# A change to a kernel

A Trainium2 kernel in Tile. Each change is traced through the code before it is run; then its result is given, and at the end why.

## The inputs

From the reference program:

~~~python
D_MODEL = 2048
BATCH = 1
SEQ = 512
DEPTH = 1
HEAD_DIM = 128
D_ATTN = D_MODEL // 2
N_ATTN_HEADS = D_ATTN // HEAD_DIM
D_GMLP = D_MODEL - D_ATTN
N_GMLP_HEADS = D_GMLP // HEAD_DIM
D_MIX = D_ATTN + D_GMLP
CHUNK = 128
Q_BLOCK = 128
D_FF = 4 * D_MODEL
D_IN_PROJ = 3 * D_ATTN + N_ATTN_HEADS + 2 * D_GMLP
EPS = 1e-6
kernel_name = "hymba_fox_gmlp_hybrid_block"
_first_inputs = setup_inputs
_narrow_inputs = setup_inputs
~~~

The reference program's inputs, by name, type and shape:

~~~text
x: float32 [1, 512, 2048]
norm_mix_g: float32 [1, 2048]
w_in: float32 [1, 2048, 5128]
b_f: float32 [1, 8]
gmlp_ln_g: float32 [1, 1024]
gmlp_ln_b: float32 [1, 1024]
w_s: float32 [1, 8, 128, 128]
b_s: float32 [1, 8, 128]
attn_out_g: float32 [1, 1024]
gmlp_out_g: float32 [1, 1024]
w_out: float32 [1, 2048, 2048]
norm_ffn_g: float32 [1, 2048]
w_ff1: float32 [1, 2048, 8192]
w_ff2: float32 [1, 8192, 2048]
norm_final_g: float32 [2048]
~~~

## The kernel

This version passes the check below.

~~~python
import math
import concourse.bass as bass
from concourse import mybir
from concourse.masks import make_identity
from concourse._compat import with_exitstack
F32 = mybir.dt.float32
F32R = mybir.dt.float32r
BF16 = mybir.dt.bfloat16
AF = mybir.ActivationFunctionType
ALU = mybir.AluOpType
AX = mybir.AxisListType
PE = mybir.EngineType.PE
P = 128
D = 2048
S = 512
NT = S // P
KT = D // P
DA = 1024
H = 8
DFF = 8192
NU = DFF // 512
EPS = 1e-6
GELU_C = math.sqrt(2.0 / math.pi)
GELU_B = 0.044715
MASKED = -1.0e30
G_MIX, G_OUT, G_FFN, B_S, B_F = 0, 16, 32, 48, 56
AHEAD = 3
@with_exitstack
def hybrid_block(ctx, tc, xT, win, wf_in, wout, w1, w2, cols_in, ln_in, ws_in, gf_in, out):
    nc = tc.nc
    const = ctx.enter_context(tc.tile_pool(name="const", bufs=1))
    xs_pool = ctx.enter_context(tc.tile_pool(name="xs_pool", bufs=32))
    raw_pool = ctx.enter_context(tc.tile_pool(name="raw_pool", bufs=4))
    w_pool = ctx.enter_context(tc.tile_pool(name="w_pool", bufs=4))
    s8_pool = ctx.enter_context(tc.tile_pool(name="s8_pool", bufs=10))
    t2_pool = ctx.enter_context(tc.tile_pool(name="t2_pool", bufs=8))
    sm = ctx.enter_context(tc.tile_pool(name="sm", bufs=4))
    ps_mm = ctx.enter_context(tc.tile_pool(name="ps_mm", bufs=6, space=bass.MemoryType.PSUM))
    ps_ax = ctx.enter_context(tc.tile_pool(name="ps_ax", bufs=1, space=bass.MemoryType.PSUM))
    ctx.enter_context(tc.manual_schedule(engines={PE}))
    def s8(name, dtype=F32):
        return s8_pool.tile([P, 4, 512], dtype, tag="s8", name=name)
    def t2(name, dtype=F32):
        return t2_pool.tile([P, 512], dtype, tag="t2", name=name)
    def mm(name):
        return ps_mm.tile([P, 512], F32, tag="mm", name=name)
    def ax(name, which=0):
        return ps_ax.tile([P, 512], F32, tag=f"ax{which}", name=name)
    def f(ap):
        return ap.bitcast(F32)
    warm = t2("warm").bitcast(BF16)[:, 0:512]
    nc.vector.memset(warm, 0.0)
    nc.scalar.copy(sm.tile([P, 1], F32, tag="r", name="act_warm"), warm[:, 0:1])
    ident = const.tile([P, P], F32, name="ident")
    make_identity(nc, ident)
    ident_r = const.tile([P, P], F32R, name="ident_r")
    nc.vector.tensor_copy(ident_r, ident)
    ones_r = const.tile([P, P], F32R, name="ones_r")
    nc.gpsimd.memset(f(ones_r), 1.0)
    neg_half = const.tile([P, 1], F32, name="neg_half")
    nc.gpsimd.memset(neg_half, -0.5)
    one_col = const.tile([P, 1], F32, name="one_col")
    nc.gpsimd.memset(one_col, 1.0)
    mask = const.tile([P, P], F32, name="mask")
    nc.gpsimd.memset(mask, 0.0)
    nc.gpsimd.affine_select(out=mask, in_=mask, pattern=[[-1, P]], compare_op=ALU.is_ge,
                            fill=MASKED, base=0, channel_multiplier=1)
    cols = const.tile([P, 57], F32, name="cols")
    pwarm = ax("pwarm")
    for _ in range(12):
        nc.tensor.matmul(pwarm, lhsT=warm[:, 0:P], rhs=warm, start=True, stop=True)
    xh = [xs_pool.tile([P, 512], F32R, tag="xs", name=f"xh{k}") for k in range(KT)]
    xl = [xs_pool.tile([P, 512], F32R, tag="xs", name=f"xl{k}") for k in range(KT)]
    ss1 = const.tile([P, 512], F32, tag="ssum", name="ss1")
    xr = [s8(f"xr{c}") for c in range(4)]
    nc.scalar.dma_start(out=cols, in_=cols_in)
    def load_x(k, n, eng=None):
        (eng or nc.sync).dma_start(out=xr[k // 4][:, k % 4:k % 4 + n, :], in_=xT[k:k + n].rearrange("k p c -> p k c"))
    def split_x(k):
        t = xr[k // 4][:, k % 4, :]
        nc.scalar.copy(xh[k], t)
        nc.vector.tensor_tensor(xl[k], t, f(xh[k]), ALU.subtract)
    def square_x(k):
        t = xr[k // 4][:, k % 4, :]
        if k == 0:
            nc.scalar.activation(ss1, t, AF.Square)
        else:
            nc.scalar.activation(t, t, AF.Square)
            nc.gpsimd.tensor_tensor(ss1, ss1, t, ALU.add)
    def inv_root(dst, src, n, m, eps=EPS):
        nc.vector.tensor_scalar(dst, src, 1.0 / n, eps, ALU.mult, ALU.add)
        nc.gpsimd.tensor_tensor(dst, dst, neg_half[:, 0:1].broadcast_to([P, m]), ALU.pow)
    def sum_inv_root(r, ss, n, name):
        pr = ax(f"pr_{name}", 1)
        for tb in range(NT):
            nc.tensor.matmul(pr[:, tb:tb + 1], lhsT=ss[:, tb * P:(tb + 1) * P], rhs=one_col,
                             start=True, stop=True)
        inv_root(r, pr[:, 0:NT], n, NT)
    def spread_parts(r, name):
        dg, dh, dl = t2(f"dg_{name}"), t2(f"dh_{name}", F32R), t2(f"dl_{name}", F32R)
        for tb in range(NT):
            nc.vector.tensor_scalar(dg[:, tb * P:(tb + 1) * P], ident, r[:, tb:tb + 1], None, ALU.mult)
        nc.scalar.copy(dh, dg)
        nc.vector.tensor_tensor(dl, dg, f(dh), ALU.subtract)
        return dh, dl
    def spread(dst, dh, dl, name):
        pb = ax(f"pb_{name}", 1)
        nc.tensor.matmul(pb, lhsT=ones_r, rhs=dh, start=True, stop=False)
        nc.tensor.matmul(pb, lhsT=ones_r, rhs=dl, start=False, stop=True)
        nc.vector.tensor_copy(dst, pb)
    def mm3(ps, ah, al, bh, bl, start, stop):
        nc.tensor.matmul(ps, lhsT=ah, rhs=bh, start=start, stop=False)
        nc.tensor.matmul(ps, lhsT=ah, rhs=bl, start=False, stop=False)
        nc.tensor.matmul(ps, lhsT=al, rhs=bh, start=False, stop=stop)
    def split_w(raw, gcol, name, pool, tags):
        wh = pool.tile([P, 512], F32R, tag=tags[0], name=f"wh_{name}")
        wl = pool.tile([P, 512], F32R, tag=tags[1], name=f"wl_{name}")
        if gcol is None:
            nc.scalar.copy(wh, raw)
            nc.vector.tensor_tensor(wl, raw, f(wh), ALU.subtract)
        else:
            g = cols[:, gcol:gcol + 1]
            nc.scalar.activation(wh, raw, AF.Copy, scale=g)
            nc.vector.scalar_tensor_tensor(wl, raw, g, f(wh), ALU.mult, ALU.subtract)
        return wh, wl
    def load_pair(src, name, parts=1):
        raw = raw_pool.tile([P, 2, 512], F32, tag="raw", name=f"raw_{name}")
        flat = raw.rearrange("p a b -> p (a b)")
        for i in range(parts):
            c = slice(i * 1024 // parts, (i + 1) * 1024 // parts)
            nc.sync.dma_start(out=flat[:, c], in_=src[:, c])
        return raw
    units = []
    def unit(name, src, piece, nk, gcol, act, feature_major, done, pre=None, split=None, post=None):
        units.append(dict(name=name, src=src, piece=piece, nk=nk, gcol=gcol, act=act,
                          feature_major=feature_major, done=done, pre=pre, split=split,
                          post=post))
    tasks = []
    def start_task(gen, wait=1):
        tasks.append([wait, gen])
    def tick():
        for t in list(tasks):
            t[0] -= 1
            if t[0] <= 0:
                try:
                    t[0] = next(t[1])
                except StopIteration:
                    tasks.remove(t)
    def run_units():
        steps = [(u, k) for u in units for k in range(u["nk"])]
        ready, raws = {}, {}
        def prepare(i):
            u, k = steps[i]
            if u["pre"]:
                u["pre"](k)
            if k % 2 == 0:
                raws[0] = load_pair(u["src"][u["piece"] + k // 2], f"{u['name']}_{k}", 2 if u["pre"] and i == 0 else 1)
            if u["split"]:
                u["split"](k)
            ready[i] = split_w(raws[0][:, k % 2, :], None if u["gcol"] is None else u["gcol"] + k,
                               f"{u['name']}_{k}", w_pool, ("wh", "wl"))
            if u["post"]:
                u["post"](k)
        n = 0
        for i, (u, k) in enumerate(steps):
            while n < len(steps) and n <= i + AHEAD:
                prepare(n)
                n += 1
            if k == 0:
                u["ps"] = [mm(f"ps_{u['name']}_{m}") for m in range(4)]
            wh, wl = ready.pop(i)
            ah, al = u["act"](k)
            for m in range(4):
                c = slice(m * P, (m + 1) * P)
                first, last = k == 0, k == u["nk"] - 1
                if u["feature_major"]:
                    mm3(u["ps"][m], wh[:, c], wl[:, c], ah, al, first, last)
                else:
                    mm3(u["ps"][m], ah[:, c], al[:, c], wh, wl, first, last)
            if k == u["nk"] - 1:
                u["done"](u["ps"])
            tick()
        units.clear()
    def xact(k):
        return xh[k], xl[k]
    r1 = const.tile([P, NT], F32, name="r1")
    rB = const.tile([P, 512], F32, tag="rB", name="rB")
    def norm1_task():
        sum_inv_root(r1, ss1, D, "mix")
        parts = spread_parts(r1, "mix")
        yield 2
        spread(rB, *parts, "mix")
    v_half = {}
    def v_done(half):
        def done(ps):
            vh, vl = s8(f"vh{half}", F32R), s8(f"vl{half}", F32R)
            for tb in range(NT):
                r = r1[:, tb:tb + 1]
                nc.scalar.activation(vh[:, tb, :], ps[tb], AF.Copy, scale=r)
                nc.vector.scalar_tensor_tensor(vl[:, tb, :], ps[tb], r, f(vh[:, tb, :]), ALU.mult, ALU.subtract)
            v_half[half] = (vh, vl)
            if half == 0:
                gates()
        return done
    nFr = const.tile([P, 512], F32R, tag="nF", name="nFr")
    nFq = const.tile([P, NT, H], F32, name="nFq")
    gate = {}
    def gates_load():
        wf = t2("wf")[:, 0:P].rearrange("p (k c) -> p k c", c=H)
        nc.sync.dma_start(out=wf, in_=wf_in)
        gate["wf"], gate["wf2"] = wf, s8("wf2", F32R)
        nc.gpsimd.memset(gate["wf2"].bitcast(F32), 0.0)
        nc.gpsimd.memset(nFr.bitcast(F32), 0.0)
    def gates_prepare():
        wf_g = t2("wf_g")[:, 0:P].rearrange("p (k c) -> p k c", c=H)
        nc.vector.tensor_tensor(wf_g, gate["wf"], cols[:, 0:KT].unsqueeze(2).broadcast_to([P, KT, H]), ALU.mult)
        wf2_v = gate["wf2"].rearrange("p a b -> p (a b)").rearrange("p (k c) -> p k c", c=P)
        nc.scalar.copy(wf2_v[:, :, 0:H], wf_g)
        nc.vector.tensor_tensor(wf2_v[:, :, 32:32 + H], wf_g, f(wf2_v[:, :, 0:H]), ALU.subtract)
        gate["w"] = wf2_v
    def gates():
        pz = ax("pz")
        for k in range(KT):
            nc.tensor.matmul(pz, lhsT=gate["w"][:, k, :], rhs=xh[k], start=(k == 0), stop=False)
            nc.tensor.matmul(pz, lhsT=gate["w"][:, k, :], rhs=xl[k], start=False, stop=(k == KT - 1))
        start_task(gates_task(pz))
    def gates_task(pz):
        zf = t2("zf")
        nc.vector.tensor_copy(zf, pz)
        dup = t2("dup")[:, 0:P]
        nc.gpsimd.memset(dup, 0.0)
        for a in (0, 32):
            nc.vector.tensor_copy(dup[0:64, a:a + H], ident[0:64, 0:H])
            nc.vector.tensor_tensor(dup[0:64, a:a + H], dup[0:64, a:a + H], ident[0:64, 32:32 + H], ALU.add)
        yield 3
        pz2 = ax("pz2", 1)
        nc.tensor.matmul(pz2, lhsT=dup, rhs=zf, start=True, stop=True)
        z = t2("z")
        nc.vector.tensor_tensor(z, pz2, rB, ALU.mult)
        nc.vector.tensor_scalar(z, z, cols[:, B_F:B_F + 1], None, ALU.add)
        nlf, e = t2("nlf"), t2("e")
        nc.vector.tensor_scalar(nlf, z, 0.0, None, ALU.min)
        nc.vector.scalar_tensor_tensor(e, nlf, 2.0, z, ALU.mult, ALU.subtract)
        nc.scalar.activation(e, e, AF.Exp)
        nc.scalar.activation(e, e, AF.Ln, bias=one_col)
        nc.vector.tensor_tensor(nlf, e, nlf, ALU.subtract)
        nF, zero = t2("nF"), t2("zero")
        nc.gpsimd.memset(zero, 0.0)
        nc.vector.tensor_tensor_scan(nF, nlf, zero, 0.0, ALU.add, ALU.add)
        nFh = t2("nFh", F32R)
        nc.scalar.copy(nFh[0:64], nF[0:64])
        nc.scalar.copy(nFr[0:H], nF[0:H])
        nc.vector.tensor_tensor(nFr[32:32 + H], nF[32:32 + H], f(nFh[32:32 + H]), ALU.subtract)
        yield 4
        pF = ax("pF", 1)
        for tb in range(NT):
            nc.tensor.transpose(pF[:, tb * P:(tb + 1) * P], nF[:, tb * P:(tb + 1) * P], ident)
        nc.vector.tensor_copy(nFq, pF.rearrange("p (t c) -> p t c", t=NT)[:, :, 0:H])
    qk = {}
    attnT = {}
    rA = const.tile([P, 512], F32, tag="nF", name="rA")
    attn_h, attn_l = [None] * 2, [None] * 2
    def qk_done(u):
        def done(ps):
            qkh, qkl = s8(f"qkh{u}", F32R), s8(f"qkl{u}", F32R)
            for m in range(4):
                t = t2(f"qkt{u}_{m}")
                nc.vector.scalar_tensor_tensor(t, ps[m], 1.0 / math.sqrt(128.0) if m < 2 else 1.0, rB,
                                               ALU.mult, ALU.mult)
                nc.scalar.copy(qkh[:, m, :], t)
                nc.vector.tensor_tensor(qkl[:, m, :], t, f(qkh[:, m, :]), ALU.subtract)
            qk[u] = (qkh, qkl)
            heads.append(2 * u)
            heads.append(2 * u + 1)
        return done
    heads = []
    def attention_task():
        for h in range(H):
            while not heads:
                yield 1
            heads.pop(0)
            start_task(head_task(h), 2)
            yield 8
    def head_task(h):
        i = h % 2
        hc = slice((h % 4) * P, (h % 4 + 1) * P)
        qkh, qkl = qk[h // 2]
        sel = sm.tile([P, P], F32R, tag="sel", name=f"sel{h}", bufs=2)
        nc.vector.tensor_tensor(sel, ident[:, h:h + 1].broadcast_to([P, P]),
                                ident[:, 32 + h:33 + h].broadcast_to([P, P]), ALU.add)
        pB = ax(f"pB{h}", 1)
        nc.tensor.matmul(pB, lhsT=sel, rhs=nFr, start=True, stop=True)
        nFk, nFm = t2(f"nFk{h}"), t2(f"nFm{h}")
        nc.scalar.copy(nFk, pB)
        nc.vector.tensor_tensor(nFm.rearrange("p (t c) -> p t c", c=P), pB.rearrange("p (t c) -> p t c", c=P),
                                mask.unsqueeze(1).broadcast_to([P, NT, P]), ALU.add)
        p = {}
        def scores(qb):
            n = (qb + 1) * P
            q = slice(qb * P, n)
            pS = ax(f"pS{h}_{qb}")
            mm3(pS[:, 0:n], qkh[:, i, q], qkl[:, i, q], qkh[:, 2 + i, 0:n], qkl[:, 2 + i, 0:n], True, True)
            p[qb] = t2(f"p{h}_{qb}")
            mx = sm.tile([P, 2], F32, tag="mx", name=f"mx{h}_{qb}")
            m = mx[:, 0:1]
            if qb:
                nc.vector.tensor_tensor_reduce(p[qb][:, 0:qb * P], pS[:, 0:qb * P], nFk[:, 0:qb * P], 1.0, -3.0e38,
                                               ALU.add, ALU.max, accum_out=m)
            nc.vector.tensor_tensor_reduce(p[qb][:, q], pS[:, q], nFm[:, q], 1.0, m if qb else -3.0e38,
                                           ALU.add, ALU.max, accum_out=mx[:, 1:2])
            nFc = nFq[:, qb, h:h + 1]
            nc.vector.tensor_scalar(m, mx[:, 1:2], nFc, None, ALU.subtract)
            nc.vector.tensor_scalar(m, m, -1.0, nFc, ALU.mult, ALU.subtract)
            rs = sm.tile([P, 1], F32, tag="rs", name=f"rs{h}_{qb}")
            nc.scalar.activation(p[qb][:, 0:n], p[qb][:, 0:n], AF.Exp, bias=m, accum_out=rs)
            nc.vector.reciprocal(rs, rs)
            nc.vector.tensor_scalar(p[qb][:, 0:n], p[qb][:, 0:n], rs, None, ALU.mult)
        def transposes(qb):
            q = slice(qb * P, (qb + 1) * P)
            pT = ax(f"pT{h}_{qb}", 1)
            for kb in range(qb + 1):
                nc.tensor.transpose(pT[:, kb * P:(kb + 1) * P], p[qb][:, kb * P:(kb + 1) * P], ident)
            pTv = pT.rearrange("p (k c) -> p k c", c=P)[:, 0:qb + 1, :]
            nc.scalar.copy(pth[:, 0:qb + 1, q], pTv)
            nc.vector.tensor_tensor(ptl[:, 0:qb + 1, q], pTv, f(pth[:, 0:qb + 1, q]), ALU.subtract)
        scores(0)
        yield 1
        scores(1)
        yield 1
        scores(2)
        yield 1
        pth, ptl = s8(f"pth{h}", F32R), s8(f"ptl{h}", F32R)
        transposes(0)
        scores(3)
        yield 1
        transposes(1)
        yield 1
        transposes(2)
        yield 1
        transposes(3)
        yield 3
        vh, vl = v_half[h // 4]
        pO = ax(f"pO{h}", 1)
        for kb in range(NT):
            c = slice(kb * P, S)
            mm3(pO[:, c], vh[:, kb, hc], vl[:, kb, hc], pth[:, kb, c], ptl[:, kb, c], kb == 0, kb == NT - 1)
        if h % 4 == 0:
            attnT[h // 4] = s8(f"attnT{h // 4}")
        a = attnT[h // 4][:, h % 4, :]
        nc.scalar.copy(a, pO)
        if h == 0:
            attnT["ss"] = const.tile([P, 512], F32, tag="ssum", name="ssa")
            nc.gpsimd.tensor_tensor(attnT["ss"], a, a, ALU.mult)
        else:
            sq = t2(f"sqa{h}")
            nc.gpsimd.tensor_tensor(sq, a, a, ALU.mult)
            nc.gpsimd.tensor_tensor(attnT["ss"], attnT["ss"], sq, ALU.add)
        if h == H - 1:
            yield 3
            r = sm.tile([P, NT], F32, tag="rt", name="rt_attn")
            sum_inv_root(r, attnT["ss"], DA, "attn")
            parts = spread_parts(r, "attn")
            yield 5
            spread(rA, *parts, "attn")
    def attn_split_task():
        for c in range(2):
            attn_h[c], attn_l[c] = s8(f"ah{c}", F32R), s8(f"al{c}", F32R)
            for j in range(4):
                nc.scalar.copy(attn_h[c][:, j, :], attnT[c][:, j, :])
                nc.vector.tensor_tensor(attn_l[c][:, j, :], attnT[c][:, j, :], f(attn_h[c][:, j, :]), ALU.subtract)
                yield 1
    def gelu_take(ps, dst):
        for tb in range(NT):
            nc.scalar.activation(dst[:, tb, :], ps[tb], AF.Copy, scale=r1[:, tb:tb + 1])
    def gelu_twice(z, name):
        w = t2(f"w{name}")
        nc.scalar.activation(w, z, AF.Square)
        nc.vector.scalar_tensor_tensor(w, w, 1.0 / GELU_B, z, ALU.add, ALU.mult)
        nc.scalar.activation(w, w, AF.Tanh, scale=GELU_C * GELU_B)
        nc.vector.scalar_tensor_tensor(z, w, 1.0, z, ALU.add, ALU.mult)
    gv, gvh, gvl = {}, {}, {}
    bn = const.tile([P, NT, 2, 6], F32, name="bn")
    mv = const.tile([P, NT, 2], F32, name="mv")
    rstd = const.tile([P, NT], F32, name="rstd")
    gate_w = {}
    def spatial_weight(h):
        ws = sm.tile([P, P], F32, tag="sel", name=f"ws{h}", bufs=2)
        wsh = sm.tile([P, P], F32R, tag="wsh", name=f"wsh{h}", bufs=2)
        wsl = sm.tile([P, P], F32R, tag="wsl", name=f"wsl{h}", bufs=2)
        nc.gpsimd.dma_start(out=ws, in_=ws_in[h])
        nc.gpsimd.affine_select(out=ws, in_=ws, pattern=[[1, P]], compare_op=ALU.is_ge,
                                fill=0.0, base=0, channel_multiplier=-1)
        nc.scalar.copy(wsh, ws)
        nc.vector.tensor_tensor(wsl, ws, f(wsh), ALU.subtract)
        gate_w[h] = wsh, wsl
    def zv_done(c):
        def done(ps):
            gv[c] = s8(f"gv{c}")
            gelu_take(ps, gv[c])
            start_task(zv_task(c))
        return done
    def zv_task(c):
        if c == 0:
            gate_w["ln"] = s8("ln")
            nc.scalar.dma_start(out=gate_w["ln"], in_=ln_in.broadcast_to([P, 4, 512]))
        for tb in range(NT):
            gelu_twice(gv[c][:, tb, :], f"zv{c}_{tb}")
            nc.vector.bn_stats(bn[:, tb, c, :], gv[c][:, tb, :])
            yield 1
        if c == 0:
            return
        ln = gate_w["ln"]
        for tb in range(NT):
            nc.vector.bn_aggr(mv[:, tb, :], bn[:, tb, :, :].rearrange("p a b -> p (a b)"))
        inv_root(rstd.unsqueeze(2), mv[:, :, 1:2], 1.0, NT, 4.0 * EPS)
        yield 1
        for cc in range(2):
            gvh[cc], gvl[cc] = s8(f"gvh{cc}", F32R), s8(f"gvl{cc}", F32R)
            for tb in range(NT):
                g = gv[cc][:, tb, :]
                nc.vector.scalar_tensor_tensor(g, g, mv[:, tb, 0:1], ln[:, cc, :], ALU.subtract, ALU.mult)
                nc.vector.scalar_tensor_tensor(g, g, rstd[:, tb:tb + 1], ln[:, 2 + cc, :], ALU.mult, ALU.add)
                nc.scalar.copy(gvh[cc][:, tb, :], g)
                nc.vector.tensor_tensor(gvl[cc][:, tb, :], g, f(gvh[cc][:, tb, :]), ALU.subtract)
                yield 1
    ssg = const.tile([P, NT, 2], F32, name="ssg")
    rg = const.tile([P, NT], F32, name="rg")
    rG = const.tile([P, 512], F32, tag="rB", name="rG")
    gm_h, gm_l = [None] * 2, [None] * 2
    def zu_done(c):
        def done(ps):
            u = s8(f"u{c}")
            gelu_take(ps, u)
            start_task(mix_task(c, u))
        return done
    def mix_task(c, u):
        def mix(j):
            h = 4 * c + j
            hc = slice(j * P, (j + 1) * P)
            pm = ax(f"pm{h}").rearrange("p (t c) -> p t c", c=P)
            wsh, wsl = gate_w[h]
            mm3(pm, wsh, wsl, gvh[c][:, :, hc], gvl[c][:, :, hc], True, True)
            nc.vector.scalar_tensor_tensor(u[:, :, hc], pm, cols[:, B_S + h:B_S + h + 1], u[:, :, hc],
                                           ALU.add, ALU.mult)
        def turn(j):
            if j == 0:
                gm_h[c], gm_l[c] = s8(f"gh{c}", F32R), s8(f"gl{c}", F32R)
            pg = ax(f"pg{c}_{j}", 1 - j % 2)
            for tb in range(NT):
                nc.tensor.transpose(pg[:, tb * P:(tb + 1) * P], u[:, tb, j * P:(j + 1) * P], ident)
            nc.scalar.copy(gm_h[c][:, j, :], pg)
            nc.vector.tensor_tensor(gm_l[c][:, j, :], pg, f(gm_h[c][:, j, :]), ALU.subtract)
        for tb in range(NT):
            gelu_twice(u[:, tb, :], f"zu{c}_{tb}")
            spatial_weight(4 * c + tb) if tb < 2 else None
            yield 1
        yield 2
        mix(0)
        spatial_weight(4 * c + 2)
        yield 1
        mix(1)
        spatial_weight(4 * c + 3)
        yield 2
        mix(2)
        yield 1
        mix(3)
        turn(0)
        if c == 0:
            start_task(attn_split_task())
        yield 2
        turn(1)
        yield 1
        turn(2)
        for tb in range(NT):
            nc.scalar.activation(t2(f"sqg{c}_{tb}"), u[:, tb, :], AF.Square, accum_out=ssg[:, tb, c:c + 1])
        if c == 1:
            nc.vector.tensor_reduce(rg, ssg, axis=AX.X, op=ALU.add)
            inv_root(rg, rg, DA, NT, 4.0 * EPS)
            parts = spread_parts(rg, "gm")
        yield 1
        turn(3)
        if c == 1:
            yield 4
            spread(rG, *parts, "gm")
    oa = {}
    ffn = {}
    rF = const.tile([P, 512], F32, tag="rB", name="rF")
    def a_done(c):
        def done(ps):
            oa[c] = s8(f"oa{c}")
            for m in range(4):
                o = oa[c][:, m, :]
                nc.vector.tensor_tensor(o, ps[m], rA, ALU.mult)
                nc.gpsimd.tensor_tensor(o, o, f(xh[4 * c + m]), ALU.add)
                nc.gpsimd.tensor_tensor(o, o, f(xl[4 * c + m]), ALU.add)
        return done
    def g_done(c):
        def done(ps):
            for m in range(4):
                k = 4 * c + m
                o = oa[c][:, m, :]
                t = t2(f"x2_{k}")
                nc.vector.tensor_tensor(t, ps[m], rG, ALU.mult)
                nc.vector.tensor_tensor(t, t, o, ALU.add)
                nc.scalar.copy(xh[k], t)
                nc.vector.tensor_tensor(xl[k], t, f(xh[k]), ALU.subtract)
                if k == 0:
                    ffn["ss"] = const.tile([P, 512], F32, tag="ssum", name="ssf")
                    nc.scalar.activation(ffn["ss"], t, AF.Square)
                else:
                    nc.scalar.activation(t, t, AF.Square)
                    nc.gpsimd.tensor_tensor(ffn["ss"], ffn["ss"], t, ALU.add)
            if c == 3:
                start_task(norm2_task(), 6)
                start_task(residual_task(), 2)
        return done
    def norm2_task():
        r = sm.tile([P, NT], F32, tag="rt", name="rt_ffn")
        sum_inv_root(r, ffn["ss"], D, "ffn")
        parts = spread_parts(r, "ffn")
        yield 4
        spread(rF, *parts, "ffn")
    acc = []
    def residual_task():
        for c in range(4):
            acc.append(s8(f"acc{c}"))
            for m in range(4):
                k = 4 * c + m
                px = ax(f"px{k}")
                for tb in range(NT):
                    tcols = slice(tb * P, (tb + 1) * P)
                    nc.tensor.matmul(px[:, tcols], lhsT=xh[k][:, tcols], rhs=ident_r, start=True, stop=False)
                    nc.tensor.matmul(px[:, tcols], lhsT=xl[k][:, tcols], rhs=ident_r, start=False, stop=True)
                nc.scalar.copy(acc[c][:, :, m * P:(m + 1) * P], px.rearrange("p (t c) -> p t c", c=P))
                yield 1
    sq2 = {}
    def f1_done(u):
        def done(ps):
            sh, sl = s8(f"sh{u}", F32R), s8(f"sl{u}", F32R)
            for m in range(4):
                a = t2(f"a{u}_{m}")
                nc.vector.scalar_tensor_tensor(a, ps[m], 0.0, rF, ALU.max, ALU.mult)
                nc.scalar.activation(a, a, AF.Square)
                nc.scalar.copy(sh[:, m, :], a)
                nc.vector.tensor_tensor(sl[:, m, :], a, f(sh[:, m, :]), ALU.subtract)
            sq2[u] = (sh, sl)
        return done
    def f2_done(fb):
        def done(ps):
            for tb in range(NT):
                a = acc[fb][:, tb, :]
                nc.vector.tensor_tensor(a, a, ps[tb], ALU.add)
        return done
    def s_act(u):
        return lambda k: (sq2[u][0][:, k, :], sq2[u][1][:, k, :])
    def last_unit():
        u = NU - 1
        sh, sl = sq2[u]
        gf = s8("gf")
        nc.scalar.dma_start(out=gf, in_=gf_in.broadcast_to([P, 4, 512]))
        for tb in range(NT):
            tcols = slice(tb * P, (tb + 1) * P)
            ps = [mm(f"psl_{tb}_{fb}") for fb in range(4)]
            ss = sm.tile([P, 4], F32, tag="ss", name=f"ss{tb}")
            r = sm.tile([P, 1], F32, tag="r", name=f"r{tb}")
            for fb in range(4):
                a = acc[fb][:, tb, :]
                for k in range(4):
                    wh, wl = last_w[fb, k]
                    mm3(ps[fb], sh[:, k, tcols], sl[:, k, tcols], wh, wl, k == 0, k == 3)
                nc.vector.tensor_tensor(a, a, ps[fb], ALU.add)
                nc.scalar.activation(t2(f"sql{tb}_{fb}"), a, AF.Square, accum_out=ss[:, fb:fb + 1])
                if fb < 3:
                    nc.gpsimd.tensor_tensor(a, a, gf[:, fb, :], ALU.mult)
            nc.vector.tensor_reduce(r, ss, axis=AX.X, op=ALU.add)
            inv_root(r, r, D, 1)
            for fb in (3, 0, 1, 2):
                a = acc[fb][:, tb, :]
                if fb == 3:
                    nc.vector.scalar_tensor_tensor(a, a, r, gf[:, fb, :], ALU.mult, ALU.mult)
                elif fb == 1:
                    nc.vector.tensor_scalar(a, a, r, None, ALU.mult)
                else:
                    nc.scalar.activation(a, a, AF.Copy, scale=r)
                nc.sync.dma_start(out=out[tb * P:(tb + 1) * P, fb * 512:(fb + 1) * 512], in_=a)
    last_w = {}
    def last_weights_task():
        for kp in range(2):
            for fb in range(4):
                raw = load_pair(w2[((NU - 1) * 4 + fb) * 2 + kp], f"last{fb}_{kp}")
                for kk in range(2):
                    last_w[fb, 2 * kp + kk] = split_w(raw[:, kk, :], None, f"last{fb}_{2 * kp + kk}",
                                                      xs_pool, ("xs", "xs"))
                yield 1
    def first_load(k):
        if k == 0:
            load_x(0, 1)
            load_x(1, 1, nc.scalar)
        elif k % 2 == 0:
            load_x(k, 2)
    def first_post(k):
        square_x(k)
        if k == 4:
            gates_load()
        if k == 12:
            gates_prepare()
        if k == KT - 1:
            start_task(norm1_task(), AHEAD)
    def in_unit(i, name, feature_major, done, *hooks):
        unit(name, win, 8 * i, KT, G_MIX, xact, feature_major, done, *hooks)
    in_unit(0, "v0", False, v_done(0), first_load, split_x, first_post)
    in_unit(1, "qk0", True, qk_done(0))
    in_unit(2, "qk1", True, qk_done(1))
    in_unit(3, "v1", False, v_done(1))
    in_unit(4, "qk2", True, qk_done(2))
    in_unit(5, "qk3", True, qk_done(3))
    in_unit(6, "zv0", False, zv_done(0))
    in_unit(7, "zv1", False, zv_done(1))
    in_unit(8, "zu0", False, zu_done(0))
    in_unit(9, "zu1", False, zu_done(1))
    def a_unit(c):
        unit(f"oa{c}", wout, 8 * c, 8, G_OUT,
             lambda k: (attn_h[k // 4][:, k % 4, :], attn_l[k // 4][:, k % 4, :]), True, a_done(c))
    def g_unit(c):
        unit(f"og{c}", wout, 8 * c + 4, 8, G_OUT + 8,
             lambda k: (gm_h[k // 4][:, k % 4, :], gm_l[k // 4][:, k % 4, :]), True, g_done(c))
    a_unit(0)
    a_unit(1)
    g_unit(0)
    g_unit(1)
    a_unit(2)
    g_unit(2)
    a_unit(3)
    g_unit(3)
    def f1_unit(u):
        unit(f"f{u}", w1, 8 * u, KT, G_FFN, xact, True, f1_done(u))
    def f2_unit(u):
        for fb in range(4):
            unit(f"g{u}_{fb}", w2, (4 * u + fb) * 2, 4, None, s_act(u), False, f2_done(fb))
    f1_unit(0)
    for u in range(1, NU):
        f1_unit(u)
        if u < NU - 1:
            f2_unit(u - 1)
    start_task(attention_task())
    run_units()
    start_task(last_weights_task())
    f2_unit(NU - 2)
    run_units()
    last_unit()
def _pieces(np, w):
    k, c = w.shape
    return w.reshape(k // 256, 2, P, c // 512, 512).transpose(3, 0, 2, 1, 4).reshape(-1, P, 1024)
def kernel(**inputs):
    import numpy as _np
    import concourse.bacc as _bacc
    import concourse.tile as _tile
    from concourse import mybir as _mybir
    from concourse.bass_utils import run_bass_kernel_spmd as _run
    a = {k: _np.asarray(v) for k, v in inputs.items()}
    w_in = a["w_in"][0]
    z0 = 3 * DA + H
    order = [w_in[:, 2 * DA:2 * DA + 512]]
    for u in range(4):
        if u == 2:
            order.append(w_in[:, 2 * DA + 512:3 * DA])
        order += [w_in[:, 256 * u:256 * (u + 1)], w_in[:, DA + 256 * u:DA + 256 * (u + 1)]]
    order += [w_in[:, z0 + DA:z0 + 2 * DA], w_in[:, z0:z0 + DA]]
    columns = [a["norm_mix_g"][0], a["attn_out_g"][0], a["gmlp_out_g"][0], a["norm_ffn_g"][0], a["b_s"][0].reshape(-1)]
    forget = _np.zeros((1, P), a["b_f"].dtype)
    forget[0, 0:H] = forget[0, 32:32 + H] = a["b_f"][0]
    laid = {
        "xT": a["x"][0].T.reshape(KT, P, S),
        "win": _pieces(_np, _np.concatenate(order, axis=1)),
        "wf": w_in[:, 3 * DA:z0].reshape(KT, P, H).transpose(1, 0, 2),
        "wout": _pieces(_np, a["w_out"][0]),
        "w1": _pieces(_np, a["w_ff1"][0]),
        "w2": a["w_ff2"][0].reshape(NU, 2, 2, P, 4, 512).transpose(0, 4, 1, 3, 2, 5).reshape(-1, P, 1024),
        "cols": _np.concatenate([_np.concatenate(columns).reshape(56, P), forget]).T,
        "ln": _np.concatenate([a["gmlp_ln_g"][0], a["gmlp_ln_b"][0]]).reshape(1, 4, 512),
        "ws": a["w_s"][0].transpose(0, 2, 1),
        "gf": a["norm_final_g"].reshape(1, 4, 512),
    }
    nc = _bacc.Bacc("TRN2", target_bir_lowering=False, num_devices=1)
    arrays, args = {}, []
    for name, v in laid.items():
        v = _np.ascontiguousarray(v)
        arrays[f"in_{name}_dram"] = v
        args.append(nc.dram_tensor(f"in_{name}_dram", v.shape, _mybir.dt.from_np(v.dtype), kind="ExternalInput").ap())
    args.append(nc.dram_tensor("out_0_dram", (S, D), F32, kind="ExternalOutput").ap())
    with _tile.TileContext(nc) as tc:
        hybrid_block(tc, *args)
    r = _run(nc, [arrays], core_ids=[0])
    return r.results[0]["out_0_dram"].reshape(1, S, D)
~~~

## The check

Each version is built for the chip and then run in the instruction-level simulator with its race detector on. The run must end, and the outputs must be finite and agree with the reference within bounds. A version can fail by a data race, a semaphore race, a deadlock, NaN or inf, wrong values, a read of memory that it has not written, or a refusal by the build. The simulator fills memory that was never written with NaN and refuses most reads of bytes that still belong to an earlier tile. Tile gives a tile its slot at its first write; tiles of one tag take their slots in the order in which the code first writes them, while other ready work may be reordered; a deadlock over slots is found when the kernel is built. The race detector takes semaphore waits and drains, with what follows from them, as order. Queue order serves between TensorE's matmuls and transposes, except in the row-tile case below; on another engine it does not order a compute instruction's write after an earlier compute instruction's read, whatever the distance. It also counts as data races, when nothing orders them, two engines on one PSUM bank and 32-partition quadrant, reads included; two matmuls from different row tiles of one tiling mode into one bank and quadrant; and two Pool instructions in which different Q7 cores both read or both write the same 16 partitions, the cores being counted from each operand's start partition. A wait on an engine's compute instruction covers its earlier compute instructions. Most reads of SBUF or PSUM bytes last written under another tensor's name are refused, padding included.

## Change 1, to the kernel above

~~~diff
--- before.py
+++ after.py
@@ -23,10 +23,10 @@
 GELU_C = math.sqrt(2.0 / math.pi)
 GELU_B = 0.044715
 MASKED = -1.0e30
-G_MIX, G_OUT, G_FFN, B_S, B_F = 0, 16, 32, 48, 56
+G_MIX, G_OUT, G_FFN, B_S, B_F, G_LAST = 0, 16, 32, 48, 56, 57
 AHEAD = 3
 @with_exitstack
-def hybrid_block(ctx, tc, xT, win, wf_in, wout, w1, w2, cols_in, ln_in, ws_in, gf_in, out):
+def hybrid_block(ctx, tc, xT, win, wf_in, wout, w1, w2, cols_in, ln_in, ws_in, out):
     nc = tc.nc
     const = ctx.enter_context(tc.tile_pool(name="const", bufs=1))
     xs_pool = ctx.enter_context(tc.tile_pool(name="xs_pool", bufs=32))
@@ -65,7 +65,7 @@
     nc.gpsimd.memset(mask, 0.0)
     nc.gpsimd.affine_select(out=mask, in_=mask, pattern=[[-1, P]], compare_op=ALU.is_ge,
                             fill=MASKED, base=0, channel_multiplier=1)
-    cols = const.tile([P, 57], F32, name="cols")
+    cols = const.tile([P, 73], F32, name="cols")
     pwarm = ax("pwarm")
     for _ in range(12):
         nc.tensor.matmul(pwarm, lhsT=warm[:, 0:P], rhs=warm, start=True, stop=True)
@@ -498,21 +498,19 @@
         def done(ps):
             for m in range(4):
                 k = 4 * c + m
-                o = oa[c][:, m, :]
-                t = t2(f"x2_{k}")
+                o, t = oa[c][:, m, :], t2(f"x2_{k}")
                 nc.vector.tensor_tensor(t, ps[m], rG, ALU.mult)
-                nc.vector.tensor_tensor(t, t, o, ALU.add)
-                nc.scalar.copy(xh[k], t)
-                nc.vector.tensor_tensor(xl[k], t, f(xh[k]), ALU.subtract)
+                nc.vector.tensor_tensor(o, o, t, ALU.add)
+                nc.scalar.copy(xh[k], o)
+                nc.vector.tensor_tensor(xl[k], o, f(xh[k]), ALU.subtract)
                 if k == 0:
                     ffn["ss"] = const.tile([P, 512], F32, tag="ssum", name="ssf")
-                    nc.scalar.activation(ffn["ss"], t, AF.Square)
+                    nc.scalar.activation(ffn["ss"], o, AF.Square)
                 else:
-                    nc.scalar.activation(t, t, AF.Square)
+                    nc.scalar.activation(t, o, AF.Square)
                     nc.gpsimd.tensor_tensor(ffn["ss"], ffn["ss"], t, ALU.add)
             if c == 3:
                 start_task(norm2_task(), 6)
-                start_task(residual_task(), 2)
         return done
     def norm2_task():
         r = sm.tile([P, NT], F32, tag="rt", name="rt_ffn")
@@ -520,19 +518,6 @@
         parts = spread_parts(r, "ffn")
         yield 4
         spread(rF, *parts, "ffn")
-    acc = []
-    def residual_task():
-        for c in range(4):
-            acc.append(s8(f"acc{c}"))
-            for m in range(4):
-                k = 4 * c + m
-                px = ax(f"px{k}")
-                for tb in range(NT):
-                    tcols = slice(tb * P, (tb + 1) * P)
-                    nc.tensor.matmul(px[:, tcols], lhsT=xh[k][:, tcols], rhs=ident_r, start=True, stop=False)
-                    nc.tensor.matmul(px[:, tcols], lhsT=xl[k][:, tcols], rhs=ident_r, start=False, stop=True)
-                nc.scalar.copy(acc[c][:, :, m * P:(m + 1) * P], px.rearrange("p (t c) -> p t c", c=P))
-                yield 1
     sq2 = {}
     def f1_done(u):
         def done(ps):
@@ -547,42 +532,58 @@
         return done
     def f2_done(fb):
         def done(ps):
-            for tb in range(NT):
-                a = acc[fb][:, tb, :]
-                nc.vector.tensor_tensor(a, a, ps[tb], ALU.add)
+            for m in range(4):
+                a = oa[fb][:, m, :]
+                nc.vector.tensor_tensor(a, a, ps[m], ALU.add)
         return done
     def s_act(u):
         return lambda k: (sq2[u][0][:, k, :], sq2[u][1][:, k, :])
     def last_unit():
-        u = NU - 1
-        sh, sl = sq2[u]
-        gf = s8("gf")
-        nc.scalar.dma_start(out=gf, in_=gf_in.broadcast_to([P, 4, 512]))
-        for tb in range(NT):
-            tcols = slice(tb * P, (tb + 1) * P)
-            ps = [mm(f"psl_{tb}_{fb}") for fb in range(4)]
-            ss = sm.tile([P, 4], F32, tag="ss", name=f"ss{tb}")
-            r = sm.tile([P, 1], F32, tag="r", name=f"r{tb}")
+        sh, sl = sq2[NU - 1]
+        n = S // 2
+        for half in range(2):
+            last = half == 1
+            c = slice(half * n, (half + 1) * n)
+            ss = const.tile([P, 512], F32, tag="ssum", name=f"ssl{half}")[:, 0:n]
             for fb in range(4):
-                a = acc[fb][:, tb, :]
-                for k in range(4):
-                    wh, wl = last_w[fb, k]
-                    mm3(ps[fb], sh[:, k, tcols], sl[:, k, tcols], wh, wl, k == 0, k == 3)
-                nc.vector.tensor_tensor(a, a, ps[fb], ALU.add)
-                nc.scalar.activation(t2(f"sql{tb}_{fb}"), a, AF.Square, accum_out=ss[:, fb:fb + 1])
-                if fb < 3:
-                    nc.gpsimd.tensor_tensor(a, a, gf[:, fb, :], ALU.mult)
-            nc.vector.tensor_reduce(r, ss, axis=AX.X, op=ALU.add)
-            inv_root(r, r, D, 1)
-            for fb in (3, 0, 1, 2):
-                a = acc[fb][:, tb, :]
-                if fb == 3:
-                    nc.vector.scalar_tensor_tensor(a, a, r, gf[:, fb, :], ALU.mult, ALU.mult)
-                elif fb == 1:
-                    nc.vector.tensor_scalar(a, a, r, None, ALU.mult)
+                for m in range(4):
+                    a, mc = oa[fb][:, m, c], slice(m * P, (m + 1) * P)
+                    ps = mm(f"psl_{half}_{fb}_{m}")[:, 0:n]
+                    for k in range(4):
+                        wh, wl = last_w[fb, k]
+                        mm3(ps, wh[:, mc], wl[:, mc], sh[:, k, c], sl[:, k, c], k == 0, k == 3)
+                    nc.vector.tensor_tensor(a, a, ps, ALU.add)
+                    if fb == 0 and m == 0:
+                        nc.scalar.activation(ss, a, AF.Square)
+                    else:
+                        sq = t2(f"sql{half}_{fb}_{m}")[:, 0:n]
+                        nc.scalar.activation(sq, a, AF.Square)
+                        nc.vector.tensor_tensor(ss, ss, sq, ALU.add)
+                    g = cols[:, G_LAST + 4 * fb + m:G_LAST + 4 * fb + m + 1]
+                    nc.scalar.activation(a, a, AF.Copy, scale=g)
+            last_norm(half, ss, c, n)
+    def last_norm(half, ss, c, n):
+        pr = ax(f"pr_last{half}", 0)
+        for j in range(n // P):
+            nc.tensor.matmul(pr[:, j:j + 1], lhsT=ss[:, j * P:(j + 1) * P], rhs=one_col, start=True, stop=True)
+        r = sm.tile([P, NT], F32, tag="rt", name=f"rt_last{half}")[:, 0:n // P]
+        inv_root(r, pr[:, 0:n // P], D, n // P)
+        dg = t2(f"dg_last{half}")[:, 0:n]
+        for j in range(n // P):
+            nc.vector.tensor_scalar(dg[:, j * P:(j + 1) * P], ident, r[:, j:j + 1], None, ALU.mult)
+        pb = ax(f"pb_last{half}", 1)[:, 0:n]
+        nc.tensor.matmul(pb, lhsT=f(ones_r), rhs=dg, start=True, stop=True)
+        rT = t2(f"rT{half}")[:, 0:n]
+        nc.scalar.copy(rT, pb)
+        for fb in range(4):
+            for m in range(4):
+                a = oa[fb][:, m, c]
+                if m == 3:
+                    nc.gpsimd.tensor_tensor(a, a, rT, ALU.mult)
                 else:
-                    nc.scalar.activation(a, a, AF.Copy, scale=r)
-                nc.sync.dma_start(out=out[tb * P:(tb + 1) * P, fb * 512:(fb + 1) * 512], in_=a)
+                    nc.vector.tensor_tensor(a, a, rT, ALU.mult)
+            nc.sync.dma_start(out=out[fb * 512:(fb + 1) * 512, c].rearrange("(m p) c -> p m c", p=P),
+                              in_=oa[fb][:, :, c])
     last_w = {}
     def last_weights_task():
         for kp in range(2):
@@ -636,7 +637,7 @@
         unit(f"f{u}", w1, 8 * u, KT, G_FFN, xact, True, f1_done(u))
     def f2_unit(u):
         for fb in range(4):
-            unit(f"g{u}_{fb}", w2, (4 * u + fb) * 2, 4, None, s_act(u), False, f2_done(fb))
+            unit(f"g{u}_{fb}", w2, (4 * u + fb) * 2, 4, None, s_act(u), True, f2_done(fb))
     f1_unit(0)
     for u in range(1, NU):
         f1_unit(u)
@@ -676,10 +677,9 @@
         "wout": _pieces(_np, a["w_out"][0]),
         "w1": _pieces(_np, a["w_ff1"][0]),
         "w2": a["w_ff2"][0].reshape(NU, 2, 2, P, 4, 512).transpose(0, 4, 1, 3, 2, 5).reshape(-1, P, 1024),
-        "cols": _np.concatenate([_np.concatenate(columns).reshape(56, P), forget]).T,
+        "cols": _np.concatenate([_np.concatenate(columns).reshape(56, P), forget, a["norm_final_g"].reshape(KT, P)]).T,
         "ln": _np.concatenate([a["gmlp_ln_g"][0], a["gmlp_ln_b"][0]]).reshape(1, 4, 512),
         "ws": a["w_s"][0].transpose(0, 2, 1),
-        "gf": a["norm_final_g"].reshape(1, 4, 512),
     }
     nc = _bacc.Bacc("TRN2", target_bir_lowering=False, num_devices=1)
     arrays, args = {}, []
@@ -687,8 +687,8 @@
         v = _np.ascontiguousarray(v)
         arrays[f"in_{name}_dram"] = v
         args.append(nc.dram_tensor(f"in_{name}_dram", v.shape, _mybir.dt.from_np(v.dtype), kind="ExternalInput").ap())
-    args.append(nc.dram_tensor("out_0_dram", (S, D), F32, kind="ExternalOutput").ap())
+    args.append(nc.dram_tensor("out_0_dram", (D, S), F32, kind="ExternalOutput").ap())
     with _tile.TileContext(nc) as tc:
         hybrid_block(tc, *args)
     r = _run(nc, [arrays], core_ids=[0])
-    return r.results[0]["out_0_dram"].reshape(1, S, D)
+    return _np.ascontiguousarray(r.results[0]["out_0_dram"].T).reshape(1, S, D)
~~~

### Trace

1. Hunks in the diff's order.
 - Constants: `G_LAST` = 57; the parameter `gf_in` goes.
 - `cols` grows from 57 to 73 columns (+64 bytes per partition).
 - `g_done`: the residual sum goes into `o`, a slice of `oa[c]` (tag "s8"), instead of `t` (tag "t2"); `xh`, `xl` and the squares read `o`; the start of `residual_task` goes.
 - `residual_task` and `acc` go (four "s8" tiles, ax0 banks).
 - `f2_done` adds into `oa[fb][:, m, :]`.
 - `last_unit` is rewritten in two token halves of 256 columns, on `mm`, "ssum", "t2" and `oa`; `last_norm` is new, on ax0, ax1, "rt" and "t2".
 - `f2_unit` becomes feature-major.
 - Host: `cols` gains `norm_final_g`, `gf` goes, and the output is (D, S), transposed on return.

2. `cols`. The host array is 56 + 1 + KT = 16 rows, so 73 rows of 128, transposed to [128, 73]. G_LAST + 4*fb + m runs 57 to 72, and row j of `norm_final_g.reshape(16, 128)` holds features 128j to 128j+127, which is feature block 4*fb + m. Shapes agree, and the one DMA `nc.scalar.dma_start(out=cols, in_=cols_in)` writes all of it. The argument list loses `gf_in` on both sides: `laid` keeps xT, win, wf, wout, w1, w2, cols, ln, ws, in the parameters' order. Closed.

3. `g_done` values. `a_done` leaves in `oa[c][:, m, :]` the sum ps*rA + xh + xl. Now `t` = ps*rG and `o` = o + t, the same x2. `xh[k]` is rewritten from `o` after `a_done(c)` has read the old one, because g(c) follows a(c). The engines and memories are those of legal operations: VectorE reads one PSUM operand, Pool reads SBUF only. Values hold.

4. Lifetimes of `oa`. Before, the last accessor of `oa[c]` was the add into `t` in `g_done(c)`, so its slot came free there. Now `f2_done`, `last_unit` and the output DMA in `last_norm` all touch `oa[fb]`, so all four live from their `a_done` to the end of the kernel. Question: do ten "s8" slots suffice (`s8_pool` has `bufs=10`, untouched)?

5. Count in the FFN, for u ≥ 1: `oa` takes 4, and `sq2[u-1]` and `sq2[u]` take 2 each, so 8. The order f1(u), f2(u-1), f1(u+1) lets `sh{u-1}`, `sl{u-1}` go before the next pair. 8 ≤ 10, so the FFN closes.

6. Count in the output projection. The unit order is unchanged: a0, a1, g0, g1, a2, g2, a3, g3.
 - `attn_h[0..1]`, `attn_l[0..1]`: 4 tiles, read by every `a_unit` through `attn_h[k // 4][:, k % 4, :]`, last by a3.
 - `gm_h[0..1]`, `gm_l[0..1]`: 4 tiles, read by every `g_unit`, last by g3.
 - a0 and a1 done: oa0, oa1. That makes 8 + 2 = 10, all slots. `u` and `attnT` have had their last readers in `mix_task` and `attn_split_task`.
 - g0 and g1 done: formerly oa0 and oa1 were released here. Now neither is.
 - a2 done: `oa[2] = s8("oa2")` asks, at its first write, for an eleventh slot.

7. Can a slot come free without that write? The candidates are the ten holders.
 - oa0 and oa1: their last accessors are the output DMAs at the end, behind everything.
 - The `attn_*` tiles: their last readers are a3's matmuls. The `gm_*` tiles: g3's matmuls.
 - PE is under `manual_schedule(engines={PE})`, so its order is the code's: a2, g2, a3, g3.
 
 The first write to oa2 is `nc.vector.tensor_tensor(o, ps[m], rA, ALU.mult)`, the evacuation of a2's four `mm` banks. The pool `ps_mm` has 6 banks. a2 holds 4, since nothing else reads its `ps`. g2 asks for `u["ps"] = [mm(...) for m in range(4)]`; the 2 banks left serve m = 0 and 1, and m = 2 needs one of a2's. In g2's k = 0 step the PE therefore stops at m = 2. a3 is behind g2 on PE, so a3's reads of `attn_h` never issue and no "s8" slot is released.

8. The cycle: oa2's first write waits for a slot; the nearest slot waits for a3's matmuls; those wait in PE order for g2; g2's third bank waits for a2's evacuation, which is oa2's first write. Would more PSUM help? Even with banks enough, g2's evacuation and then oa3 would need a twelfth slot. While a3 and g3 are still to run, 8 + oa0 + oa1 + oa2 = 11 > 10. Reordering of other ready work changes nothing here, because each of the ten holders has a reader behind the blocked write. This follows on every schedule.

9. The unchanged code as a check of the count: there the peak is also 8 + 2 = 10, and g0, g1 placed ahead of a2 give back both `oa` slots. The count agrees with `bufs=10`, so no holder was miscounted. In particular, `gh1`, `gl1` are written in `turn(0)` of `mix_task(1)`, about ten ticks after zu1, before a1 ends, hence well before oa2.

10. The remaining places, briefly. `f2_unit` feature-major: `mm3(u["ps"][m], wh[:, c], wl[:, c], ah, al, ...)` gives [feature, token] for block fb, m, matching `oa[fb][:, m, :]`. `last_unit`: `ps` is 256 columns of one bank, lhsT `wh[:, mc]` 128 columns, rhs `sh[:, k, c]`, one accumulation group per bank; `last_w` is filled by 8 ticks of `last_weights_task` during the last f2's 16 steps.

11. `last_norm`: `lhsT=ss[...]`, `rhs=one_col` is the form of `sum_inv_root`. The ones matmul reads `f(ones_r)` and `dg`, both F32 and both written. `r` holds 2 columns and `inv_root` gets m = 2. The "ssum" tile for half 1 waits for half 0's readers, which come earlier in PE order. The squares of `a` precede its scaling by g in code order and by dependency. The output slice rearranged `"(m p) c -> p m c"` matches [128, 4, 256]. No second fault in these.

12. Weighing. The arithmetic of the feature-major tail holds. The one fault is slot pressure: eleven "s8" tiles live at a2's evacuation against ten slots, closing a ring through PE order and the six `mm` banks. It does not depend on a schedule, and a slot deadlock is found when the kernel is built, ahead of any value or race. Forecast: deadlock.

Verdict before the run: it deadlocks (chance of passing: 3 in 100).

### Result

The version deadlocked.

~~~text
DeadlockException: Deadlock detected!
Tile oa2_5203 (needed by I-5204, InstTensorTensor from kernel.py::493) is waiting for a slot of tag 's8' of pool 's8_pool' (bufs=10); all of that tag's slots are held by ah0_4159, ah1_4266, al0_4160, al1_4267, gh0_4134, gh1_4558, gl0_4135, gl1_4559, oa0_4497, oa1_4710.
Tile wh_og2_4_5238 (needed by I-5240, InstActivation from kernel.py::123) is waiting for a slot of tag 'wh' of pool 'w_pool' (bufs=4); all of that tag's slots are held by wh_og2_0_5153, wh_og2_1_5169, wh_og2_2_5187, wh_og2_3_5216.
Tile ps_og2_2_5222 (needed by I-5230, InstMatmult from kernel.py::112) is waiting for a slot of tag 'mm' of pool 'ps_mm' (bufs=6); all of that tag's slots are held by ps_oa2_0_5067, ps_oa2_1_5068, ps_oa2_2_5069, ps_oa2_3_5070, ps_og2_0_5220, ps_og2_1_5221.
Tile raw_oa3_4_5404 (needed by I-5405, InstDMACopy from kernel.py::131) is waiting for a slot of tag 'raw' of pool 'raw_pool' (bufs=4); all of that tag's slots are held by raw_oa3_0_5304, raw_oa3_2_5338, raw_og2_4_5236, raw_og2_6_5270.
If the tiles on a line above must be live at the same time, raise bufs= for their tag or give some of them another tag.
  line 691, in kernel: with _tile.TileContext(nc) as tc:
~~~

## Trying a fix

Steps 4 and 6 to 8 found it: the ten "s8" holders are the eight ah/al/gh/gl tiles plus oa0 and oa1; oa2 waits, and ps_og2_2 waits behind it. The repair ends each oa at g_done and rebuilds x2 from xh + xl at the first f2_done.

~~~diff
--- before.py
+++ after.py
@@ -531,9 +531,16 @@
             sq2[u] = (sh, sl)
         return done
-    def f2_done(fb):
+    def f2_done(u, fb):
         def done(ps):
+            if u == 0:
+                oa[fb] = s8(f"acc{fb}")
             for m in range(4):
                 a = oa[fb][:, m, :]
-                nc.vector.tensor_tensor(a, a, ps[m], ALU.add)
+                if u == 0:
+                    k = 4 * fb + m
+                    nc.vector.tensor_tensor(a, ps[m], f(xh[k]), ALU.add)
+                    nc.vector.tensor_tensor(a, a, f(xl[k]), ALU.add)
+                else:
+                    nc.vector.tensor_tensor(a, a, ps[m], ALU.add)
         return done
     def s_act(u):
@@ -638,5 +645,5 @@
     def f2_unit(u):
         for fb in range(4):
-            unit(f"g{u}_{fb}", w2, (4 * u + fb) * 2, 4, None, s_act(u), True, f2_done(fb))
+            unit(f"g{u}_{fb}", w2, (4 * u + fb) * 2, 4, None, s_act(u), True, f2_done(u, fb))
     f1_unit(0)
     for u in range(1, NU):
~~~

g0 and g1 again release oa0 and oa1 before oa2, so the projection peaks at ten. In the FFN, four acc tiles and two pairs of sh and sl make eight. No pool grows; xh and xl hold x2 until f1 of the last block, later than these reads, and the four sums stay feature-major. The main remaining risk is a fault in the new tail, which the deadlock hid; its slots, shapes and accumulation groups recount cleanly. Chance of passing: 89 in 100.

The patched version passed the check.

The run confirms the slot count and the hidden tail, within the check; the patched version was not run on a chip. The patch cures the fault: `oa` tiles end at `g_done` as before the change. It gives up carrying x2 in `oa` into the FFN: the first `f2_done` rebuilds it from `xh` and `xl` with 16 further VectorE adds. The sums stay feature-major. No other printed place needs the mend.

## Why change 1 failed

The rule is in the message: a tile waits while all slots of its tag are held. PE's fixed order is in the code, `tc.manual_schedule(engines={PE})`.

Before change 1, `o` was last read by `nc.vector.tensor_tensor(t, t, o, ALU.add)`, and `residual_task` made its `acc` tiles only after g3, when the output projection's tiles had had their last readers.

On a chip. The build stops while the instructions are being ordered, so no program exists and nothing reaches a chip.

The trace in hindsight. Steps 6 and 7 decided it: ten holders counted, then the chain through PE order and six `mm` banks.

Step 8 is false in "Even with banks enough, g2's evacuation and then oa3 would need a twelfth slot." With 12 banks, more than the 8 that PSUM has and so no remedy, a2, g2 and a3 could hold 4 each, a3's matmuls could issue, and the four `attn_*` slots would come free for oa2 and oa3 (not run). Its sum of 11 > 10 holds only until a3's matmuls have run, not until g3 has.

The passing run bears out steps 10 and 11 as to the feature-major tail: `last_unit` and `last_norm` are unchanged in the patched version, and `f2_unit` stays feature-major.

To carry over. When a change keeps a tile live past its old last reader, recount the slots of its tag at each later first write, and follow whether the holders' last readers all sit behind something that itself waits for the blocked write; here that was PE's fixed order and the PSUM banks which the blocked write must empty.
